# A change to a kernel

A Trainium2 kernel in Tile. Each change is traced through the code before it is run; then its result is given, and at the end why.

## The inputs

From the reference program:

~~~python
D_MODEL = 1024
BATCH = 1
SEQ = 2048
DEPTH = 2
GRID_W = 64
CTX_LEN = 256
N_MIXERS = 2
BLK = 128
WINDOW = 128
ROPE_BASE = 10000.0
EPS = 1e-6
NEG_INF = -1e30
A_HEADS = 16
A_KV_HEADS = 4
A_GROUP = A_HEADS // A_KV_HEADS
A_HEAD_DIM = 64
A_WIDTH = A_HEADS * A_HEAD_DIM
A_KV_WIDTH = A_KV_HEADS * A_HEAD_DIM
A_IN = A_WIDTH + 2 * A_KV_WIDTH + A_WIDTH
B_HEADS = 16
B_NOPE = 64
B_ROPE = 32
B_V = 64
B_Q_RANK = 256
B_KV_RANK = 128
B_WIDTH = B_HEADS * B_V
B_IN = B_Q_RANK + B_KV_RANK + B_ROPE + B_WIDTH
kernel_name = "hybrid_swa_sink_mla_dit_prefix"
_drawn_inputs = setup_inputs
def setup_inputs(seed: int = 0) -> dict:
    key = jax.random.key(seed)
    ks = jax.random.split(key, 24)
    f = jnp.float32
    D = D_MODEL
    def w(k, shape, fan_in):
        return jax.random.normal(k, shape, f) * fan_in ** -0.5
    def gain(k, n):
        return 1.0 + 0.02 * jax.random.normal(k, (n,), f)
    return {
        "x": jax.random.normal(ks[0], (BATCH, SEQ, D), f),
        "c": jax.random.normal(ks[1], (BATCH, D), f),
        "ctx": jax.random.normal(ks[2], (BATCH, CTX_LEN, D), f),
        "c_ctx": jax.random.normal(ks[3], (D,), f),
        "norm_g_0": gain(ks[4], D),
        "ada_w_0": w(ks[5], (D, 3 * D), D),
        "ada_b_0": 0.02 * jax.random.normal(ks[6], (3 * D,), f),
        "a_w_in_0": w(ks[7], (D, A_IN), D),
        "a_sinks_0": 0.5 * jax.random.normal(ks[8], (A_HEADS,), f),
        "a_w_o_0": w(ks[9], (A_WIDTH, D), A_WIDTH),
        "norm_g_1": gain(ks[10], D),
        "ada_w_1": w(ks[11], (D, 3 * D), D),
        "ada_b_1": 0.02 * jax.random.normal(ks[12], (3 * D,), f),
        "b_w_in_1": w(ks[13], (D, B_IN), D),
        "b_q_norm_1": gain(ks[14], B_Q_RANK),
        "b_w_uq_1": w(ks[15], (B_Q_RANK, B_HEADS * (B_NOPE + B_ROPE)), B_Q_RANK),
        "b_kv_norm_1": gain(ks[16], B_KV_RANK),
        "b_w_ukv_1": w(ks[17], (B_KV_RANK, B_HEADS * (B_NOPE + B_V)), B_KV_RANK),
        "b_w_o_1": w(ks[18], (B_WIDTH, D), B_WIDTH),
        "final_g": gain(ks[19], D),
    }
def setup_inputs(seed=0):
    import zlib
    import numpy as np
    out = dict(_drawn_inputs(seed))
    spreads = {}
    factors = {'norm_g_0': 8.0,
     'ada_b_0': 3.583,
     'a_sinks_0': 8.0,
     'norm_g_1': 8.0,
     'ada_b_1': 4.819,
     'b_q_norm_1': 8.0,
     'b_kv_norm_1': 8.0,
     'final_g': 2.824}
    for name, (base, spread) in spreads.items():
        noise = np.random.default_rng([zlib.crc32(name.encode()), seed]).standard_normal(out[name].shape)
        drawn = base * np.exp(spread * noise) if base else spread * noise
        out[name] = __import__('jax').numpy.asarray(drawn.astype(out[name].dtype))
    for name, factor in factors.items():
        out[name] = (out[name] * factor).astype(out[name].dtype)
    return out
~~~

## The kernel

This version passes the check below. Parts that the changes do not touch are left out, as marked.

~~~python
from contextlib import ExitStack
import concourse.bass as bass
import concourse.tile as tile
from concourse import mybir
from concourse.masks import make_identity
from concourse._compat import with_exitstack
F32 = mybir.dt.float32
F32R = mybir.dt.float32r
F16 = mybir.dt.float16
BF16 = mybir.dt.bfloat16
AF = mybir.ActivationFunctionType
ALU = mybir.AluOpType
AX = mybir.AxisListType
PSUM = bass.MemoryType.PSUM
DRAM = bass.MemoryType.DRAM
D = 1024
KT = 8
S = 2048
C = 256
T = S + C
NT = T // 128
# ... lines 22 to 24 left out
ET = mybir.EngineType
ORDERED = {ET.PE, ET.Activation, ET.DVE, ET.Pool}
@with_exitstack
def body(ctx: ExitStack, tc: tile.TileContext, x, c, ctxt, c_ctx, norm_g_0, ada_w_0, ada_b_0,
# ... lines 29 to 31 left out
    V, A, G, PE = nc.vector, nc.scalar, nc.gpsimd, nc.tensor
    def dma(out, in_, eng=None):
        f = [a.bitcast(F32) if a.dtype == F32R else a for a in (out, in_)]
        (eng or nc.sync).dma_start(out=f[0], in_=f[1])
    def mk(name, bufs=1, side="left", space=None):
        return tc.alloc_tile_pool(name=name, bufs=bufs, side=side, reuse_waits="tile",
                                  **({} if space is None else dict(space=space)))
# ... lines 39 to 41 left out
    const = ctx.enter_context(tc.tile_pool(name="const", bufs=1))
# ... lines 43 to 45 left out
    ident = const.tile([128, 128], F32, name="ident", tag="ident")
# ... lines 47 to 50 left out
    vinv = const.tile([128, 1], F32, name="vinv", tag="vinv")
    q2_d = [dtile(f"q2d{g}", [16, 128, 384], F32R) for g in range(NT // 3)]
    kk_d = dtile("kkd", [4, 128, 2, T], F32R)
    vv_d = [dtile(f"vvd{t}", [128, 256]) for t in range(NT)]
    ga_d = [dtile(f"gad{t}", [128, 8, 384]) for t in range(NT // 3)]
    x1_d = [dtile(f"x1d{t}", [128, D]) for t in range(NT)]
# ... lines 57 to 65 left out
        V.tensor_scalar(out=ms, in0=ss, scalar1=1.0 / n, scalar2=EPS, op0=ALU.mult, op1=ALU.add)
        r0 = pool.tile([128, 1], F32, name=name + "r", tag=name + "r")
        G.tensor_tensor(out=r0, in0=ms, in1=mhalf, op=ALU.pow)
        t = pool.tile([128, 1], F32, name=name + "t", tag=name + "t")
        V.tensor_tensor(out=t, in0=r0, in1=r0, op=ALU.mult)
        V.tensor_tensor(out=t, in0=t, in1=ms, op=ALU.mult)
        V.tensor_scalar(out=t, in0=t, scalar1=-0.5, scalar2=1.5, op0=ALU.mult, op1=ALU.add)
        V.tensor_tensor(out=t, in0=t, in1=r0, op=ALU.mult)
        return t
    def split_w(raw, h, l):
        G.tensor_scalar(out=h, in0=raw, scalar1=1.0, scalar2=0.0, op0=ALU.mult, op1=ALU.add)
        G.tensor_tensor(out=l, in0=raw, in1=h.bitcast(F32), op=ALU.subtract)
# ... lines 78 to 95 left out
        return pst_1.tile([128, 4, 128], F32, name="pt", tag="pt")
    def cond(pool):
        cs = pool.tile([16, 128], F32, name="cs", tag="cs", bufs=1)
        dma(out=cs[0:8], in_=c.rearrange("o (k p) -> (o k) p", p=128))
        dma(out=cs[8:16], in_=c_ctx.rearrange("(k p) -> k p", p=128))
        A.activation(out=cs, in_=cs, func=AF.Silu)
        p = bank()
        PE.transpose(out=p[:, 0, 0:16], in_=cs, identity=ident[0:16, 0:16])
        V.tensor_copy(out=silT, in_=p[:, 0, 0:16])
# ... lines 105 to 109 left out
        V.tensor_tensor(out=both[:, :, 2:4], in0=sil, in1=both[:, :, 0:2].bitcast(F32), op=ALU.subtract)
        V.tensor_copy(out=upper[:, :, 2:4], in_=zero.rearrange("p (k s) -> p k s", s=2))
# ... lines 112 to 119 left out
        dma(out=b[0:2].rearrange("p n c -> p (n c)"), in_=ada_b_0[0:2048].partition_broadcast(2), eng=A)
        dma(out=g.rearrange("p n c -> p (n c)"), in_=norm_g_0.partition_broadcast(4), eng=A)
# ... lines 122 to 140 left out
        V.tensor_tensor(out=row, in0=p[0:4, :], in1=row, op=ALU.add)
# ... lines 142 to 147 left out
        V.tensor_copy(out=cols, in_=p[:, :, 0:2])
        V.tensor_tensor(out=cols, in0=p[:, :, 2:4], in1=cols, op=ALU.add)
    ones = x_1.tile([128, 1], F32R, name="ones", tag="ones", bufs=1)
    V.tensor_scalar(out=ones, in0=ident[:, 0:1], scalar1=0.0, scalar2=1.0, op0=ALU.mult, op1=ALU.add)
    def ada1(layer, n):
        ada_w, ada_b, norm_g = ((ada_w_0, ada_b_0, norm_g_0), (ada_w_1, ada_b_1, norm_g_1))[layer]
        ns = slice(n * 512, (n + 1) * 512)
        hs = slice((n % 2) * 512, (n % 2 + 1) * 512)
        conds = range(2 if n < 4 or layer == 0 else 1)
        acc = [x_1.tile([128, 512], F32, name=f"adacc{s}", tag=f"adacc{s}", bufs=1) for s in conds]
# ... lines 158 to 167 left out
        dma(out=rows[:, 0, :], in_=ada_b[ns].unsqueeze(0))
# ... lines 169 to 186 left out
        V.tensor_reduce(out=m[:, 0:1], in_=vmx[:, 0], axis=AX.X, op=ALU.max)
        V.tensor_reduce(out=m[:, 1:2], in_=vmx[:, 1], axis=AX.X, op=ALU.min)
        V.tensor_scalar(out=m[:, 1:2], in0=m[:, 1:2], scalar1=-1.0, scalar2=None, op0=ALU.mult)
        V.tensor_tensor(out=m[:, 0:1], in0=m[:, 0:1], in1=m[:, 1:2], op=ALU.max)
        p = bank()
        PE.transpose(out=p[0:1, 0, :], in_=m[:, 0:1], identity=ident)
        r = small_1.tile([1, 128], F32, name="vr", tag="vr", bufs=1)
        V.reduce_max(out=r[:, 0:1], in_=p[0:1, 0, :], axis=AX.X)
        V.tensor_scalar(out=r[:, 0:1], in0=r[:, 0:1], scalar1=1e-30, scalar2=2.0 ** -14, op0=ALU.max, op1=ALU.mult)
        V.tensor_copy(out=r[:, 1:128], in_=r[:, 0:1].broadcast_to([1, 127]))
        p = bank()
        PE.transpose(out=p[:, 0, 0:1], in_=r, identity=ident[0:1, 0:1])
        V.tensor_copy(out=vinv, in_=p[:, 0, 0:1])
        V.reciprocal(out=vsc, in_=vinv)
    hts, tabs = {}, {}
    def modulated(g):
        xs = []
        def load(j):
            xt = work_1.tile([128, D], F32, name="xt", tag="xt", bufs=3)
# ... lines 206 to 217 left out
        def turned(k):
            if k == 0:
                hts[g] = [hp_1.tile([128, KT, 384], F32R, name=nm, tag=nm) for nm in ("hH", "hL")]
            hH, hL = hts[g]
            p = bank()
            for j in range(3):
                PE.transpose(out=p[:, j, :], in_=xs[j][:, k * 128:(k + 1) * 128], identity=ident)
            p = p.rearrange("p a b -> p (a b)")
            tmp = work_1.tile([128, 384], F32, name="tmp", tag="tmp")
            for s, lo, hi in ((1, 0, 256), (0, 256, 384)) if g == 0 else ((0, 0, 384),):
                ca, cb = [cols_0[:, i, k, s:s + 1] for i in (1, 0)]
                A.activation(out=hH[:, k, lo:hi], in_=p[:, lo:hi], func=AF.Identity, bias=cb, scale=ca)
                V.tensor_scalar(out=tmp[:, lo:hi], in0=p[:, lo:hi], scalar1=ca, scalar2=cb, op0=ALU.mult, op1=ALU.add)
            V.tensor_tensor(out=hL[:, k, :], in0=tmp, in1=hH[:, k, :].bitcast(F32), op=ALU.subtract)
        return ([lambda j=j: load(j) for j in range(3)] + [lambda j=j: norm(j) for j in range(3)]
                + [lambda k=k: turned(k) for k in range(KT)])
    COLS = (1024, 0, 512, 1536, 2048)
    ws = {}
    def weights(wi, ks, first=False):
        res = ws.setdefault(wi, {})
        for k in ks:
            raw = x_1.tile([128, 512], F32, name="wraw", tag="wraw", bufs=6)
            dma(out=raw, in_=a_w_in[k * 128:(k + 1) * 128, COLS[wi]:COLS[wi] + 512])
            H = wp_1.tile([128, 512], F32R, name="wH", tag="wH")
            L = wp_1.tile([128, 512], F32R, name="wL", tag="wL")
            if wi > 2:
                split_w(raw, H, L)
            elif first and k % 2 == 0:
                A.copy(out=H[:, 0:256].rearrange("p (w m e) -> p w m e", w=2, e=16),
                       in_=raw[:, 0:256].rearrange("p (m w e) -> p w m e", w=2, e=16))
                A.copy(out=H[:, 256:512], in_=raw[:, 256:512])
                V.tensor_tensor(out=L[:, 0:256].rearrange("p (w m e) -> p w m e", w=2, e=16),
                                in0=raw[:, 0:256].rearrange("p (m w e) -> p w m e", w=2, e=16),
                                in1=H[:, 0:256].rearrange("p (w m e) -> p w m e", w=2, e=16).bitcast(F32),
                                op=ALU.subtract)
                V.tensor_tensor(out=L[:, 256:512], in0=raw[:, 256:512], in1=H[:, 256:512].bitcast(F32),
                                op=ALU.subtract)
            else:
                for u in range(2):
                    us = slice(256 * u, 256 * u + 256)
                    if wi == 0 and u == 1:
                        split_w(raw[:, us], H[:, us], L[:, us])
                    else:
                        split_w(raw[:, us].rearrange("p (m w e) -> p w m e", w=2, e=16),
                                *[a[:, us].rearrange("p (w m e) -> p w m e", w=2, e=16) for a in (H, L)])
            res[k] = (H, L)
    def block(wi, g, c0):
        hH, hL = hts[g]
        wH, wL = [[ws[wi][k][i] for k in range(KT)] for i in range(2)]
        cs_ = slice(c0, c0 + 128)
# ... lines 268 to 273 left out
    def heads(wi, g, u):
        ps_ = []
        def fin():
            cs_, sn = [tabs[g][:, i, :] for i in range(2)]
            t = [work_1.tile([128, 2, 384], F32, name=f"rt{i}", tag=f"rt{i}") for i in range(2)]
            for w in range(2):
                V.tensor_tensor(out=t[0][:, w], in0=ps_[w], in1=cs_, op=ALU.mult)
                V.tensor_tensor(out=t[1][:, w], in0=ps_[1 - w], in1=sn, op=ALU.mult)
            for w, op in enumerate((ALU.subtract, ALU.add)):
                G.tensor_tensor(out=t[0][:, w], in0=t[0][:, w], in1=t[1][:, w], op=op)
            H = work_1.tile([128, 2, 384], F32R, name="qH", tag="qH")
            L = work_1.tile([128, 2, 384], F32R, name="qL", tag="qL")
            A.copy(out=H, in_=t[0])
            V.tensor_tensor(out=L, in0=t[0], in1=H.bitcast(F32), op=ALU.subtract)
# ... lines 288 to 296 left out
        def part(w):
            ps_.append(block(wi, g, 256 * u + 128 * w))
# ... lines 299 to 301 left out
    def values(g, j):
# ... lines 303 to 305 left out
        js = slice(j * 128, (j + 1) * 128)
# ... lines 307 to 312 left out
        A.copy(out=vv, in_=p)
        for i, op in enumerate((ALU.max, ALU.min)):
            V.tensor_reduce(out=vmx[:, i, t:t + 1], in_=p, axis=AX.X, op=op)
        dma(out=vv_d[t], in_=vv)
    def gate_part(wi, g, cb):
        p = block(wi, g, cb * 128)
        gs = x_1.tile([128, 384], F32, name="gs", tag="gs")
        A.activation(out=gs, in_=p, func=AF.Silu)
        dma(out=ga_d[g][:, (wi - 3) * 4 + cb, :], in_=gs)
    def project_in(wi, g):
        if wi == 0:
            return heads(0, g, 0) + [lambda j=j: values(g, j) for j in range(3)]
        if wi < 3:
            return heads(wi, g, 0) + heads(wi, g, 1)
        return [lambda cb=cb: gate_part(wi, g, cb) for cb in range(4)]
    def run(*lists):
        together(*[l for l in lists if l])
# ... lines 330 to 333 left out
    slots = []
# ... lines 335 to 350 left out
    for hf in range(2):
        g0 = 3 * hf
        for wi in range(5 - hf):
            for g in range(g0, g0 + 3):
# ... lines 355 to 357 left out
                if wi == 4 and g == g0 + 2:
                    side = modulated(g0 + 3)
                if g == g0 + 2:
                    weights((wi + 1) % 5, range(4))
                run(project_in(wi, g), side)
            weights((wi + 1) % 5, range(4, KT))
            if hf == 1 and wi == 0:
                value_scale()
            for ln in ADA[hf].get(wi, ()):
                ada1(*ln)
            if hf == 1 and wi == 2:
                rows_1 = small_1.tile([32, 128], F32, name="arows", tag="arows", bufs=1)
                for i in range(2):
                    dma(out=rows_1[16 * i:16 * i + 16], in_=ada_d[1][i, 0:2, :].rearrange("i (k p) -> (i k) p", p=128))
                p = bank()
                PE.transpose(out=p[:, 0, 0:32], in_=rows_1, identity=ident[0:32, 0:32])
                V.tensor_copy(out=cols_1.rearrange("p s i k -> p (s i k)"), in_=p[:, 0, 0:32])
    close(pst_1, small_1, work_1)
# ... lines 376 to 383 stand in the diff
    kws = [w0p_2.tile([128, 2, 384], F32R, name=f"kw{kv}", tag=f"kw{kv}") for kv in range(4)]
    sink = w0p_2.tile([128, 16], F32, name="sink", tag="sink")
# ... lines 386 to 405 stand in the diff
            wt.sort(key=lambda j: (j + 1) % 3)
        return dict(kv=kv, t=t, wt=wt, nw=len(wt) * 128, nk=len(wt) * 128 + 256)
    units = [unit(t, kv) for t in range(NT) for kv in range(4)]
    ogs, rest = {}, []
    def load_unit(u):
        kv, t, wt = u["kv"], u["t"], u["wt"]
        hs = slice(kv * 4, kv * 4 + 4)
        new = [] if not wt else wt if t in (NC_, NT - 1) else [t + 1]
        u["kw"] = kws[kv]
        for i, j in enumerate(new):
            o = (i if t == NT - 1 else (j + 1) % 3) * 128
# ... lines 417 to 521 stand in the diff
    def project(t):
        hold = {}
        ogH, ogL = ogs.pop(t)
        def part(nh, k):
            ns = slice(nh * 512, (nh + 1) * 512)
            if k == 0:
                hold["p"] = psy_2.tile([128, 512], F32, name="py", tag="py")
                if nh == 0:
                    if t in (0, NC_):
                        gates[0] = w1_2.tile([128, D], F32, name="gate", tag="gate")
                        dma(out=gates[0], in_=ada_d[0][1 if t == 0 else 0, 2].partition_broadcast(128))
                    hold["x"] = late_2.tile([128, D], F32, name="xt", tag="xt")
                    dma(out=hold["x"], in_=tok_src(t))
            p, xt = hold["p"], hold["x"]
            PE.matmul(p, ogH[:, k, :], woH[:, k, ns], start=(k == 0), stop=False)
            PE.matmul(p, ogH[:, k, :], woL[:, k, ns], start=False, stop=False)
            PE.matmul(p, ogL[:, k, :], woH[:, k, ns], start=False, stop=(k == KT - 1))
            if k < KT - 1:
                return
            y = late_2.tile([128, 512], F32, name="y", tag="y", bufs=1)
# ... lines 542 to 606 stand in the diff
    ckL = ckp.tile([128, T], F32R, name="ckL", tag="ckL")
    late_3 = mk("b1l")
    small_3 = mk("b1s", 2)
    work_3 = mk("b1k")
    w2_3 = mk("b1w2")
    wp_3 = mk("b1c")
    hp_3 = mk("b1h", 2)
    x2_3 = mk("b1x", 2)
    pst_3 = mk("b1pt", 3, space=PSUM)
    psm_3 = mk("b1pm", 3, space=PSUM)
    wH = w2_3.tile([128, KT, 416], F32R, name="wbH", tag="wbH")
    wL = w2_3.tile([128, KT, 416], F32R, name="wbL", tag="wbL")
    def split_in(raw, h, l, eng):
        A.copy(out=h, in_=raw)
        eng.tensor_tensor(out=l, in0=raw, in1=h.bitcast(F32), op=ALU.subtract)
    def gate_w(k):
        raw = raw_3[:, (k % 4) * 1024:(k % 4 + 1) * 1024]
        dma(out=raw, in_=b_w_in[k * 128:(k + 1) * 128, 416:1440])
        split_in(raw, wgH[:, k], wgL[:, k], G if k % 4 < 2 else V)
    def rope_k(dst, src, lt):
# ... lines 627 to 629 left out
        V.tensor_tensor(out=t1, in0=src, in1=csb[:, lt, :], op=ALU.mult)
        for w in range(2):
            V.tensor_tensor(out=v(t2)[:, :, w, :], in0=v(src)[:, :, 1 - w, :], in1=v(snb[:, lt, :])[:, :, w, :], op=ALU.mult)
        G.tensor_tensor(out=dst, in0=v(t1), in1=v(t2), op=ALU.add)
    grp = {}
    def fetch(t):
        xt = (x2_3 if t in (2, 3) else work_3).tile([128, D], F32, name="xt", tag="xt", bufs=2)
        dma(out=xt, in_=x1_d[t])
        grp["x", t] = xt
    def front(gi):
        st = {}
        def norm(j):
            t = 2 * gi + j
            ss = small_3.tile([128, 1], F32, name="ss", tag="ss")
            xt = st["x", j] = grp.pop(("x", t))
            junk = work_3.tile([128, D], BF16, name="junk", tag="junk")
            A.activation(out=junk, in_=xt, func=AF.Square, accum_out=ss)
            r = rstd(small_3, ss, D, "rs")
            A.activation(out=xt, in_=xt, func=AF.Copy, scale=r)
        def turned(u):
            if u == 0:
                if gi < NT // 2 - 1:
                    hb = hp_3.tile([128, 2, KT, 256], F32R, name="hb", tag="hb")
                else:
                    hb = pre_2.tile([128, 2, KT, 256], F32R, name="hb8", tag="pre")
                grp[gi] = [hb[:, 0], hb[:, 1]]
            hH, hL = grp[gi]
            p = pst_3.tile([128, 4, 128], F32, name="pt", tag="pt")
            for i in range(4):
                k = 2 * u + i // 2
                PE.transpose(out=p[:, i, :], in_=st["x", i % 2][:, k * 128:(k + 1) * 128], identity=ident)
            p = p.rearrange("p (k j) c -> p k (j c)", k=2)
            tmp = work_3.tile([128, 2, 256], F32, name="tmp", tag="tmp")
            s = 1 if gi == 0 else 0
            for i in range(2):
                k = 2 * u + i
                ca, cb = [cols_1[:, s, q, k:k + 1] for q in (1, 0)]
                A.activation(out=hH[:, k, :], in_=p[:, i], func=AF.Identity, bias=cb, scale=ca)
                V.tensor_scalar(out=tmp[:, i], in0=p[:, i], scalar1=ca, scalar2=cb, op0=ALU.mult, op1=ALU.add)
            us = slice(2 * u, 2 * u + 2)
            V.tensor_tensor(out=hL[:, us, :], in0=tmp, in1=hH[:, us, :].bitcast(F32), op=ALU.subtract)
            if u == 3 and 0 < gi < NT // 2 - 1:
                for j in range(2):
                    fetch(2 * gi + 2 + j)
        def proj(j, u):
            t = 2 * gi + j
            c0 = 0 if t >= NC_ else 256
            js = slice(j * 128, (j + 1) * 128)
# ... lines 678 to 688 left out
            for lo, hi in ((0, 256), (256, 384)):
# ... lines 690 to 693 left out
                A.activation(out=sq[:, 0:hi - lo], in_=p[:, lo:hi], func=AF.Square, accum_out=ssq)
                r = rstd(small_3, ssq, hi - lo, f"rq{lo}")
                V.scalar_tensor_tensor(out=cn[:, lo:hi], in0=p[:, lo:hi], scalar=r, in1=gqk[:, lo:hi],
                                       op0=ALU.mult, op1=ALU.mult)
# ... lines 698 to 702 left out
        def latents(j):
            t = 2 * gi + j
            ts = slice(t * 128, (t + 1) * 128)
            cn = st["cn", j]
            pc = pst_3.tile([128, 4, 128], F32, name="pt", tag="pt")
            if t >= NC_:
                for k in range(2):
                    PE.transpose(out=pc[:, k, :], in_=cn[:, k * 128:(k + 1) * 128], identity=ident)
            PE.transpose(out=pc[:, 2, :], in_=cn[:, 256:384], identity=ident)
            PE.transpose(out=pc[0:96, 3, :], in_=cn[:, 320:416], identity=ident)
            if t >= NC_:
# ... lines 714 to 716 left out
                A.copy(out=cqH, in_=pc[:, 0:2, :])
                V.tensor_tensor(out=cqL, in0=pc[:, 0:2, :], in1=cqH.bitcast(F32), op=ALU.subtract)
            A.copy(out=ckH[:, ts], in_=pc[:, 2, :])
            V.tensor_tensor(out=ckL[:, ts], in0=pc[:, 2, :], in1=ckH[:, ts].bitcast(F32), op=ALU.subtract)
            krs = late_3.tile([32, 2, 128], F32R, name="krs", tag="krs")
            A.copy(out=krs[:, 0, :], in_=pc[64:96, 3, :])
            V.tensor_tensor(out=krs[:, 1, :], in0=pc[64:96, 3, :], in1=krs[:, 0, :].bitcast(F32),
                            op=ALU.subtract)
            dma(out=krh_d[:, ts], in_=krs[:, 0, :])
            dma(out=krl_d[:, ts], in_=krs[:, 1, :])
        def query(p, c0):
            cqH, cqL = st["cq"]
            cs_ = slice(c0, c0 + 128)
# ... lines 730 to 733 left out
        def q_nope(b):
# ... lines 735 to 738 left out
            A.copy(out=st["qn"][:, b % 2, :], in_=p)
# ... lines 740 to 742 left out
        def q_rope(r):
# ... lines 744 to 750 left out
            V.tensor_tensor(out=t[0], in0=p, in1=st["tab"][:, 0:1, :].broadcast_to([128, 2, 256]), op=ALU.mult)
# ... lines 752 to 764 left out
    def gates_of(gi):
        hH, hL = grp[gi]
        st = {}
        def part(cb, u):
# ... lines 769 to 776 left out
            if u == 1:
                gs = wk_3.tile([128, 256], F32, name="gs", tag="gs", bufs=2)
# ... lines 779 to 785 left out
        dma(out=g2, in_=b_kv_norm.rearrange("(p o) -> p o", o=1))
        V.tensor_tensor(out=g2, in0=g2, in1=g2, op=ALU.mult)
        wv = work_3.tile([128, 16, 64], F32, name="wv", tag="xt", bufs=2)
        dma(out=wv, in_=b_w_ukv.rearrange("p (h w d) -> p h w d", w=2, d=64)[:, :, 1, :])
        wv = wv.rearrange("p h d -> p (h d)")
        A.activation(out=wv, in_=wv, func=AF.Square)
# ... lines 792 to 795 left out
        V.tensor_scalar(out=sc, in0=p[:, 0:8], scalar1=1e-30, scalar2=None, op0=ALU.max)
        G.tensor_tensor(out=sc, in0=sc, in1=mhalf.broadcast_to([128, 8]), op=ALU.pow)
        V.tensor_scalar(out=sc, in0=sc, scalar1=2.0 ** 14 / 128.0 ** 0.5, scalar2=None, op0=ALU.mult)
        dma(out=svb_d.rearrange("(j p) -> p j", p=128), in_=sc)
        r = small_3.tile([128, 8], F32, name="sr", tag="sr", bufs=1)
        V.reciprocal(out=r, in_=sc)
# ... lines 802 to 813 left out
    dma(out=csb, in_=cos_b.rearrange("(t p) d -> p t d", p=128))
    dma(out=snb, in_=sin_b.rearrange("(t p) d -> p t d", p=128))
    gqk = wp_3.tile([128, 384], F32, name="gqk", tag="gqk")
    dma(out=gqk[:, 0:256], in_=b_q_norm.partition_broadcast(128))
    dma(out=gqk[:, 256:384], in_=b_kv_norm.partition_broadcast(128))
    u_raw = raw_3[:, 0:3072].rearrange("p (k n) -> p k n", n=1536)
    for i in range(2):
        dma(out=u_raw[:, i], in_=b_w_uq[i * 128:(i + 1) * 128, :])
# ... lines 822 to 833 left out
    for i in range(2):
        raw = u_raw[:, i].rearrange("p (h d) -> p h d", d=96)
# ... lines 836 to 851 left out
    LAG = 4
# ... lines 853 to 860 left out
        dma(out=kT[i][0][64:96, :], in_=krh_d)
        dma(out=kT[i][1][64:96, :], in_=krl_d)
    wu = {}
    def wu_steps(j):
        st = {}
        def load():
            st["raw"] = wu_4.tile([128, 4, 2, 64], F32, name="wuraw", tag="wuraw", bufs=1)
# ... lines 868 to 871 left out
            G.tensor_tensor(out=st["raw"][:, :, 1, :], in0=st["raw"][:, :, 1, :], in1=st["sb"], op=ALU.mult)
# ... lines 873 to 896 left out
        dma(out=kT[1][i][0:64, ks], in_=stash[64 * i:64 * i + 64, ks], eng=A)
    vts = {}
    def gen_v(j, t, p):
# ... lines 900 to 904 left out
        vt = (vpB if j % 2 else vpA).tile([128, 4, 128], F16, name="vt", tag="vt")
# ... lines 906 to 913 left out
            p = pss_4.tile([128, 512], F32, name="pS", tag="pS") if i % 3 else rbank()
# ... lines 915 to 932 left out
    def score(u, i):
        h, b = u["h"], u["b"]
        qH, qL = qs_[h, b // 4][0:2]
        kH, kL = kT[h % 2]
        bs = slice((b % 4) * 128, (b % 4 + 1) * 128)
        if i == 0:
            u["s"] = sp_4.tile([128, T], F32, name="s", tag="s")
            u["mx"] = small_4.tile([128, 4], F32, name="mx", tag="mx")
        s, mx = u["s"], u["mx"]
        k0, kn = KCH[i]
        ks = slice(k0, k0 + kn)
        if i == 0:
            u["p"] = pss_4.tile([128, 1024], F32, name="pA", tag="pA", bufs=1)
        p = u["p"][:, i * 512:i * 512 + 512] if i < 2 else pss_4.tile([128, 512], F32, name="pS", tag="pS")[:, 0:kn]
        PE.matmul(p, qH[:, bs], kH[:, ks], start=True, stop=False)
        PE.matmul(p, qH[:, bs], kL[:, ks], start=False, stop=False)
        PE.matmul(p, qL[:, bs], kH[:, ks], start=False, stop=True)
        if i == 0:
            return
        if i == 1:
            p, ks = u["p"], slice(0, 1024)
        V.tensor_scalar(out=s[:, ks], in0=p, scalar1=1.0, scalar2=None, op0=ALU.mult, op1=ALU.max,
                        accum_out=mx[:, i - 1:i])
    def maximum(u):
        m = u["m"] = small_4.tile([128, 1], F32, name="m", tag="m")
        V.reduce_max(out=m, in_=u["mx"], axis=AX.X)
        V.tensor_scalar(out=m, in0=m, scalar1=-SC, scalar2=PS, op0=ALU.mult, op1=ALU.add)
    sums = {}
    def expo(u):
        s, b = u["s"], u["b"]
        if b % 4 == 0:
            sums[u["h"], b // 4] = small_4.tile([128, 4], F32, name="sm", tag="sm")
        sm = sums[u["h"], b // 4]
        A.activation(out=s, in_=s, func=AF.Exp, bias=u["m"], scale=SC, accum_out=sm[:, b % 4:b % 4 + 1])
    def halves(u):
        s = u["s"]
        u["pT"] = work_4.tile([128, 2, NT, 128], F16, name="pT", tag="pT", bufs=4)
        hl = work_4.tile([128, 2, T - NP0], F16, name="hl", tag="hl", bufs=2)
        A.copy(out=hl[:, 0], in_=s[:, NP0:T])
        nc.sync.dma_start_transpose(out=u["pT"][:, 0, NP:NT], in_=hl[:, 0])
        G.tensor_tensor(out=hl[:, 1], in0=s[:, NP0:T], in1=hl[:, 0], op=ALU.subtract)
        nc.sync.dma_start_transpose(out=u["pT"][:, 1, NP:NT], in_=hl[:, 1])
    def turn(u):
        u["pt"] = []
        for r in range(2):
            p = pst_4.tile([128, 3, 128], F32, name="pt", tag="pt")
            for i in range(3):
                k0 = (3 * r + i) * 128
                PE.transpose(out=p[:, i, :], in_=u["s"][:, k0:k0 + 128], identity=ident)
            u["pt"].append(p)
    def turned(u, w):
        for r in range(2):
            ph, pl = [u["pT"][:, i, 3 * r:3 * r + 3] for i in range(2)]
            if w == 0:
                A.copy(out=ph, in_=u["pt"][r])
            else:
                V.tensor_tensor(out=pl, in0=u["pt"][r], in1=ph, op=ALU.subtract)
    outs, gts = {}, {}
    def load_gate(h, ch):
        gt = gts[h, ch] = work_4.tile([128, 256], F32, name="gt", tag="gt", bufs=4)
        for w in range(2):
            dma(out=gt[64 * w:64 * w + 64, :], in_=gb_d[2 * ch + w][h % 2 * 64:h % 2 * 64 + 64, h // 2, :],
                eng=A)
    def value(u, t):
        h, b = u["h"], u["b"]
        if t == 0:
            u["acc"] = psv_4.tile([128, 2, 128], F32, name="pV", tag="pV")
        PE.matmul(u["acc"], vts[h // 4, t][:, h % 4, :], u["pT"][:, :, t], start=(t == 0), stop=(t == NT - 1))
        if h % 4 == 3 and b == 15 and h < 15:
            vts.pop((h // 4, t))
    def gather(u):
# ... lines 1004 to 1009 left out
        acc = u["acc"]
        V.tensor_reduce(out=x[:, b % 4], in_=acc.rearrange("p w q -> p q w"), axis=AX.X, op=ALU.add)
        if b % 4 == 3:
            sm = sums[h, b // 4]
# ... lines 1014 to 1020 left out
        A.copy(out=g["l"][64 * w:64 * w + 64], in_=g["x"][64 - 64 * w:128 - 64 * w, 2 * w:2 * w + 2])
    def join(u):
        h, b = u["h"], u["b"]
        if b % 2 == 0:
            return
        g = outs[h, b // 4]
        w = b % 4 // 2
        ws_ = slice(64 * w, 64 * w + 64)
        if w:
            rb = g["rb"] = work_4.tile([128, 2, 2, 64], F32, name="rb", tag="rb", bufs=1)
            rs = sums.pop((h, b // 4))
            G.tensor_copy(out=rb, in_=rs.rearrange("p (w x) -> p x w", w=2).unsqueeze(3).broadcast_to([128, 2, 2, 64]))
        G.tensor_tensor(out=g["o"][ws_], in0=g["x"][ws_, 2 * w:2 * w + 2], in1=g["l"][ws_], op=ALU.add)
    def norms(u):
        h, b = u["h"], u["b"]
        if b % 4 != 3:
            return
        g = outs[h, b // 4]
        gt = g["gt"] = gts.pop((h, b // 4))
        pR = rbank()
        for i in range(2):
            PE.transpose(out=pR[:, i * 128:(i + 1) * 128], in_=g["rb"][:, i].rearrange("p w d -> p (w d)"), identity=ident)
        V.scalar_tensor_tensor(out=gt, in0=pR[:, 0:256], scalar=inv[:, h:h + 1], in1=gt, op0=ALU.mult, op1=ALU.mult)
    def gated(u):
        h, b = u["h"], u["b"]
        if b % 4 != 3:
            return
        g = outs[h, b // 4]
        G.tensor_tensor(out=g["gt"], in0=g["o"].rearrange("p x q -> p (x q)"), in1=g["gt"], op=ALU.mult)
# ... lines 1050 to 1055 left out
        dma(out=ob_d[b // 4][r0:r0 + 64, h // 2, :].rearrange("d (w q) -> w d q", w=2), in_=g["gt"], eng=A)
# ... lines 1057 to 1069 left out
    wraw = {}
    def wo_load(q):
        wraw[q] = x_5.tile([128, 512], F32, name="woraw", tag="woraw")
        dma(out=wraw[q], in_=b_w_o[q // 2 * 128:q // 2 * 128 + 128, q % 2 * 512:q % 2 * 512 + 512])
    def wo_split(q, w):
        h, l = [t[:, q // 2, q % 2 * 512:q % 2 * 512 + 512] for t in (woH_5, woL_5)]
        if w == 0:
            A.copy(out=h, in_=wraw[q])
        else:
            G.tensor_tensor(out=l, in0=wraw.pop(q), in1=h.bitcast(F32), op=ALU.subtract)
    units = [dict(h=h, b=b) for h in range(16) for b in range(16)]
    nu = len(units)
# ... lines 1082 to 1088 left out
    def out_steps(lt, pool, extra):
# ... lines 1090 to 1102 left out
        def part(q, k):
# ... lines 1104 to 1126 left out
            for i in range(2 if len(cuts) > 3 else 1):
                hs = slice(i * 512, (i + 1) * 512) if len(cuts) > 3 else slice(0, D)
# ... lines 1129 to 1134 left out
    def step(n):
        us, ue, ut, uv = at(n), at(n - 1), at(n - 2), at(n - LAG)
        ug, uj, ud = at(n - LAG - 1), at(n - LAG - 2), at(n - LAG - 3)
# ... lines 1138 to 1177 left out
        for _ in range(min(4, len(tail))):
# ... lines 1179 to 1191 left out
        for _ in range(min(4, len(tail))):
# ... lines 1193 to 1215 left out
        for _ in range(min(4, len(tail))):
# ... lines 1217 to 1233 left out
    for nm, src in (("gate", ada_d[1][0, 2]), ("fg", final_g)):
        box[nm] = in_5.tile([128, D], F32, name=nm, tag=nm)
# ... lines 1236 to 1251 left out
def _constants():
# ... lines 1253 to 1264 left out
    for i, f in enumerate((np.cos, np.sin)):
        rot[:, i, C:] = np.tile(f(rows["a"]).astype(np.float32).T, (4, 1))
# ... lines 1267 to 1276 left out
def kernel(**inputs):
# ... lines 1278 to 1288 left out
    for name, a in arrays.items():
        args.append(nc.dram_tensor(name, a.shape, _mybir.dt.from_np(a.dtype), kind="ExternalInput").ap())
    args.append(nc.dram_tensor("out_0_dram", (1, S, D), F32, kind="ExternalOutput").ap())
# ... lines 1292 to 1295 left out
~~~

## The check

Each version is built for the chip and then run in the instruction-level simulator with its race detector on. The run must end, and the outputs must be finite and agree with the reference within bounds. A version can fail by a data race, a semaphore race, a deadlock, NaN or inf, wrong values, a read of memory that it has not written, or a refusal by the build. The simulator fills memory that was never written with NaN and refuses most reads of bytes that still belong to an earlier tile. Tile gives a tile its slot at its first write; tiles of one tag take their slots in the order in which the code first writes them, while other ready work may be reordered; a deadlock over slots is found when the kernel is built.

## Change 1, to the kernel above

~~~diff
--- before.py
+++ after.py
@@ -376,8 +376,7 @@
     late2_2 = mk("a2v", 2)
     w0p_2 = mk("a2c")
     small_2 = mk("a2s", 3)
-    work_2 = mk("a2k", 2)
-    pss_2 = mk("a2ps", 4, space=PSUM)
+    pss_2 = mk("a2ps", 2, space=PSUM)
     kc = w0p_2.tile([128, 4, 2, 256], F32R, name="kc", tag="kc")
     for kv in range(4):
         dma(out=kc[:, kv], in_=kk_d[kv, :, :, 0:C])
@@ -386,20 +385,23 @@
     dma(out=sink, in_=a_sinks.partition_broadcast(128))
     sink8 = w0p_2.tile([128, 16], F32, name="sink8", tag="sink8")
     V.tensor_scalar(out=sink8, in0=sink, scalar1=8.0, scalar2=None, op0=ALU.mult)
-    msk = w0p_2.tile([128, 640], F32, name="msk", tag="msk")
-    dma(out=msk, in_=mask)
-    vals = {}
+    msk = w0p_2.tile([128, 3, 640], F32, name="msk", tag="msk")
+    V.memset(msk[:, :, 0:C], 0.0)
+    for r in range(3):
+        dma(out=msk[:, r, C:640], in_=mask[:, 128 * r:128 * r + 384])
+    vals, raws = {}, {}
     def load_v(t):
-        raw = late2_2.tile([128, 4, 64], F32, name="vraw", tag="vraw", bufs=2)
-        dma(out=raw.rearrange("p h d -> p (h d)"), in_=vv_d[t])
+        raws[t] = late2_2.tile([128, 4, 64], F32, name="vraw", tag="vraw", bufs=3)
+        dma(out=raws[t].rearrange("p h d -> p (h d)"), in_=vv_d[t])
         if t < NC_:
-            dst = late2_2.tile([128, 4, 128], F16, name=f"vc{t}", tag=f"vc{t}", bufs=1)
+            vals[t] = late2_2.tile([128, 4, 128], F16, name=f"vc{t}", tag=f"vc{t}", bufs=1)
         else:
-            dst = late2_2.tile([128, 4, 128], F16, name="vt", tag="vt", bufs=6)
+            vals[t] = late2_2.tile([128, 4, 128], F16, name="vt", tag="vt", bufs=6)
+    def split_v(t):
+        raw, dst = raws.pop(t), vals[t]
         A.activation(out=dst[:, :, 0:64], in_=raw, func=AF.Copy, scale=vsc)
         V.scalar_tensor_tensor(out=dst[:, :, 64:128], in0=raw, scalar=vsc, in1=dst[:, :, 0:64],
                                op0=ALU.mult, op1=ALU.subtract)
-        vals[t] = dst
     def unit(t, kv):
         wt = [j for j in range(t - 1, t + 2) if t >= NC_ and NC_ <= j < NT]
         if t < NT - 1:
@@ -417,105 +419,111 @@
             dma(out=kws[kv][:, :, o:o + 128], in_=kk_d[kv, :, :, j * 128:(j + 1) * 128])
         u["q2"] = w0p_2.tile([128, 4, 128], F32R, name="q2", tag="q2", bufs=3)
         dma(out=u["q2"], in_=q2_d[t // 3][hs, :, (t % 3) * 128:(t % 3 + 1) * 128].rearrange("h p t -> p h t"), eng=A)
-        u["mx"] = small_2.tile([128, 4, 2], F32, name="mx", tag="mx")
-        u["s"] = [None] * 4
         for j in wt if kv == 0 else []:
             if j not in vals:
                 load_v(j)
     def load_gate(u):
         kv, t = u["kv"], u["t"]
-        u["gt"] = late2_2.tile([128, 2, 128], F32, name="gt", tag="gt", bufs=2)
+        u["gt"] = late2_2.tile([128, 2, 128], F32, name="gt", tag="gt", bufs=4)
         dma(out=u["gt"], in_=ga_d[t // 3][:, 2 * kv:2 * kv + 2, (t % 3) * 128:(t % 3 + 1) * 128])
+    def sinks(u):
+        hs = slice(u["kv"] * 4, u["kv"] * 4 + 4)
+        u["s"] = work_2.tile([128, 4, 641], F32, name="s4", tag="s4")
+        u["mx"] = small_2.tile([128, 4, 2], F32, name="mx", tag="mx")
+        for o in (u["s"][:, :, u["nk"]:u["nk"] + 1], u["mx"][:, :, 1:2]):
+            G.tensor_copy(out=o, in_=sink8[:, hs].unsqueeze(2))
     def score(u, g):
-        nw, nk, kv, wt = u["nw"], u["nk"], u["kv"], u["wt"]
-        q2, mx = u["q2"], u["mx"]
-        if g % 2 == 0:
-            u["sp", g // 2] = work_2.tile([128, 2, 640], F32, name="s4", tag="s4", bufs=5)
-        s = u["s"][g] = u["sp", g // 2][:, g % 2]
+        nw, nk, kv, wt, q2 = u["nw"], u["nk"], u["kv"], u["wt"], u["q2"]
+        p = pss_2.tile([128, 1024], F32, name="pS", tag="pS")
+        PE.matmul(p[:, C:512], q2[:, g, :], kc[:, kv, 0, :], start=True, stop=False)
+        PE.matmul(p[:, C:512], q2[:, g, :], kc[:, kv, 1, :], start=False, stop=True)
+        r = 0
         if nw:
             kw = u["kw"]
-            p = pss_2.tile([128, 512], F32, name="pS", tag="pS")
-            PE.matmul(p[:, 0:nw], q2[:, g, :], kw[:, 0, 0:nw], start=True, stop=False)
-            PE.matmul(p[:, 0:nw], q2[:, g, :], kw[:, 1, 0:nw], start=False, stop=True)
-            m0 = (wt[0] - u["t"] + 1) * 128
-            assert all((wt[i] - u["t"] + 1) % 3 == (m0 // 128 + i) % 3 for i in range(len(wt)))
-            V.tensor_tensor_reduce(out=s[:, 0:nw], in0=p[:, 0:nw], in1=msk[:, m0:m0 + nw], op0=ALU.add, op1=ALU.max,
-                                   scale=1.0, scalar=-3e38, accum_out=mx[:, g, 0:1])
-        if g % 2:
-            p = pss_2.tile([128, 2, 256], F32, name="pS", tag="pS")
-            for w in range(2):
-                gw = g - 1 + w
-                PE.matmul(p[:, w], q2[:, gw, :], kc[:, kv, 0, :], start=True, stop=False)
-                PE.matmul(p[:, w], q2[:, gw, :], kc[:, kv, 1, :], start=False, stop=True)
-            for w in range(2):
-                gw = g - 1 + w
-                V.tensor_scalar(out=u["sp", g // 2][:, w, nw:nk], in0=p[:, w], scalar1=1.0, scalar2=None,
-                                op0=ALU.mult, op1=ALU.max, accum_out=mx[:, gw, 1:2])
+            PE.matmul(p[:, 512:512 + nw], q2[:, g, :], kw[:, 0, 0:nw], start=True, stop=False)
+            PE.matmul(p[:, 512:512 + nw], q2[:, g, :], kw[:, 1, 0:nw], start=False, stop=True)
+            r = wt[0] - u["t"] + 1
+            assert all((wt[i] - u["t"] + 1) % 3 == (r + i) % 3 for i in range(len(wt)))
+        V.tensor_tensor_reduce(out=u["s"][:, g, 0:nk], in0=p[:, C:C + nk], in1=msk[:, r, 0:nk], op0=ALU.add, op1=ALU.max,
+                               scale=1.0, scalar=-3e38, accum_out=u["mx"][:, g, 0:1])
     def maxima(u):
-        hs = slice(u["kv"] * 4, u["kv"] * 4 + 4)
-        mx = u["mx"]
         u["nm"] = nm = small_2.tile([128, 4], F32, name="nm", tag="nm")
-        if u["nw"]:
-            V.tensor_tensor(out=nm, in0=mx[:, :, 0], in1=mx[:, :, 1], op=ALU.max)
-            V.tensor_tensor(out=nm, in0=nm, in1=sink8[:, hs], op=ALU.max)
-        else:
-            V.tensor_tensor(out=nm, in0=mx[:, :, 1], in1=sink8[:, hs], op=ALU.max)
+        V.tensor_reduce(out=nm, in_=u["mx"], axis=AX.X, op=ALU.max)
         V.tensor_scalar(out=nm, in0=nm, scalar1=-0.125, scalar2=PS, op0=ALU.mult, op1=ALU.add)
-        u["sm"] = small_2.tile([128, 4], F32, name="sm", tag="sm")
-        u["es"] = es_ = small_2.tile([128, 4], F32, name="es", tag="es")
-        V.tensor_tensor(out=es_, in0=sink[:, hs], in1=nm, op=ALU.add)
-    def expo(u, g):
-        nk, s = u["nk"], u["s"][g]
-        A.activation(out=s[:, 0:nk], in_=s[:, 0:nk], func=AF.Exp, bias=u["nm"][:, g:g + 1],
-                     scale=0.125, accum_out=u["sm"][:, g:g + 1])
-    def sums(u):
-        sm, es_ = u["sm"], u["es"]
-        A.activation(out=es_, in_=es_, func=AF.Exp)
-        V.tensor_tensor(out=sm, in0=sm, in1=es_, op=ALU.add)
-        V.reciprocal(out=sm, in_=sm)
+    def expo(u):
+        u["sm"] = small_2.tile([128, 4], F32, name="sm", tag="sm", bufs=4)
+        for g in range(4):
+            s = u["s"][:, g, 0:u["nk"] + 1]
+            A.activation(out=s, in_=s, func=AF.Exp, bias=u["nm"][:, g:g + 1], scale=0.125, accum_out=u["sm"][:, g:g + 1])
     def halves(u):
-        nh = u["nk"]
-        hl = mid_2.tile([128, 4 * 2 * 640], F16, name="hl", tag="hl")[:, 0:8 * nh]
-        h4 = hl.rearrange("p (g w k) -> p g w k", g=4, w=2)
-        for w in range(2):
-            gs = slice(2 * w, 2 * w + 2)
-            A.copy(out=h4[:, gs, 0], in_=u["sp", w][:, :, 0:nh])
-            G.tensor_tensor(out=h4[:, gs, 1], in0=u["sp", w][:, :, 0:nh], in1=h4[:, gs, 0], op=ALU.subtract)
-        n = nh // 128
-        ht = mid_2.tile([128, 4 * 2 * 5, 128], F16, name="ht", tag="ht")[:, 0:8 * n]
-        nc.sync.dma_start_transpose(out=ht, in_=hl)
-        u["ht"] = ht.rearrange("p (g w k) q -> p g w k q", g=4, w=2)
+        nw, s = u["nw"], u["s"]
+        if not nw:
+            return
+        i = units.index(u) % 2 * 3072
+        hl = hls[:, i:i + 8 * nw]
+        hd = mid_2.tile([128, 8 * 3, 128], F16, name="hd", tag="hd", bufs=3)[:, 0:8 * nw // 128]
+        u["hd"] = hd.rearrange("p (w g k) q -> p w g k q", w=2, g=4)
+        h4 = hl.rearrange("p (w g k) -> p w g k", w=2, g=4)
+        n = nw // 32
+        A.copy(out=h4[:, 0], in_=s[:, :, C:C + nw])
+        nc.sync.dma_start_transpose(out=hd[:, 0:n], in_=hl[:, 0:4 * nw])
+        G.tensor_tensor(out=h4[:, 1], in0=s[:, :, C:C + nw], in1=h4[:, 0], op=ALU.subtract)
+        nc.sync.dma_start_transpose(out=hd[:, n:2 * n], in_=hl[:, 4 * nw:8 * nw])
+    def turn(u):
+        u["hp"] = mid_2.tile([128, 2, 4, 2, 128], F16, name="hp", tag="hp")
+        u["pt"] = []
+        for r in range(2):
+            p = pst_2.tile([128, 2, 2, 128], F32, name="pT", tag="pT")
+            for g in range(2):
+                for k in range(2):
+                    PE.transpose(out=p[:, g, k], in_=u["s"][:, 2 * r + g, k * 128:(k + 1) * 128], identity=ident)
+            u["pt"].append(p)
+            A.copy(out=u["hp"][:, 0, 2 * r:2 * r + 2], in_=p)
+    def turned(u):
+        for r in range(2):
+            ph, pl = [u["hp"][:, w, 2 * r:2 * r + 2] for w in range(2)]
+            V.tensor_tensor(out=pl, in0=u["pt"][r], in1=ph, op=ALU.subtract)
     def value(u, i):
-        wt, kv, t = u["wt"], u["kv"], u["t"]
+        wt, kv = u["wt"], u["kv"]
         n = len(wt) + 2
+        if i >= n:
+            return
         if i == 0:
             u["acc"] = psv_2.tile([128, 512], F32, name="pV", tag="pV")
-        acc = u["acc"]
-        vs = vals[(wt + [0, 1])[i]][:, kv, :]
-        ph, pl = [u["ht"][:, :, w, i, :] for w in range(2)]
-        PE.matmul(acc, vs, ph, start=(i == 0), stop=False)
-        PE.matmul(acc, vs, pl, start=False, stop=(i == n - 1))
-        if i < n - 1:
-            return
-        pr_ = pst_2.tile([128, 4, 128], F32, name="pT", tag="pT")
+        vs = vals[([0, 1] + wt)[i]][:, kv, :]
+        for w in range(2):
+            PE.matmul(u["acc"], vs, u["hp"][:, w, :, i, :] if i < 2 else u["hd"][:, w, :, i - 2, :],
+                      start=(i == 0 and w == 0), stop=(i == n - 1 and w == 1))
+    def norms(u):
+        V.reciprocal(out=u["sm"], in_=u["sm"])
         rb = late2_2.tile([128, 4, 64], F32, name="rb", tag="rb", bufs=1)
-        V.tensor_copy(out=rb, in_=u["sm"].unsqueeze(2).broadcast_to([128, 4, 64]))
+        A.copy(out=rb, in_=u["sm"].unsqueeze(2).broadcast_to([128, 4, 64]))
+        u["rb"] = rb
+    def norms_2(u):
+        rb, gt = u["rb"], u["gt"]
+        pr_ = pst_2.tile([128, 2, 2, 128], F32, name="pT", tag="pT")
         for j in range(2):
-            PE.transpose(out=pr_[:, j, :], in_=rb[:, 2 * j:2 * j + 2, :].rearrange("p g d -> p (g d)"), identity=ident)
-        gt = u["gt"]
-        V.scalar_tensor_tensor(out=gt, in0=pr_[:, 0:2], scalar=vinv, in1=gt, op0=ALU.mult, op1=ALU.mult)
-        tl = late2_2.tile([64, 2, 2, 128], F32, name="tl", tag="tl", bufs=1)
-        V.tensor_copy(out=tl, in_=acc[64:128, :].rearrange("p (j w q) -> p j w q", w=2, q=128))
-        ah = acc[0:64, :].rearrange("p (j w q) -> p j w q", w=2, q=128)
-        o = late2_2.tile([128, 2, 128], F32, name="u", tag="u", bufs=1)
+            PE.transpose(out=pr_[:, 0, j, :], in_=rb[:, 2 * j:2 * j + 2, :].rearrange("p g d -> p (g d)"), identity=ident)
+        V.scalar_tensor_tensor(out=gt, in0=pr_[:, 0], scalar=vinv, in1=gt, op0=ALU.mult, op1=ALU.mult)
+    def lower(u):
+        u["tl"] = late2_2.tile([64, 2, 2, 128], F32, name="tl", tag="tl", bufs=1)
+        A.copy(out=u["tl"], in_=u["acc"][64:128, :].rearrange("p (j w q) -> p j w q", w=2, q=128))
+    def join(u):
+        ah = u["acc"][0:64, :].rearrange("p (j w q) -> p j w q", w=2, q=128)
+        u["o"] = late2_2.tile([128, 2, 128], F32, name="u", tag="u", bufs=3)
         for w in range(2):
-            V.tensor_tensor(out=o[64 * w:64 * w + 64], in0=ah[:, :, w, :], in1=tl[:, :, w, :], op=ALU.add)
-        G.tensor_tensor(out=o, in0=o, in1=gt, op=ALU.mult)
-        if kv == 0:
+            V.tensor_tensor(out=u["o"][64 * w:64 * w + 64], in0=ah[:, :, w, :], in1=u["tl"][:, :, w, :], op=ALU.add)
+    def gated(u):
+        G.tensor_tensor(out=u["o"], in0=u["o"], in1=u["gt"], op=ALU.mult)
+    def split_o(u, w):
+        kv, t = u["kv"], u["t"]
+        if kv == 0 and w == 0:
             ogs[t] = [late_2.tile([128, 8, 128], F32R, name=nm, tag=nm) for nm in ("ogH", "ogL")]
         ogH, ogL = [a[:, kv * 2:kv * 2 + 2, :] for a in ogs[t]]
-        A.copy(out=ogH, in_=o)
-        V.tensor_tensor(out=ogL, in0=o, in1=ogH.bitcast(F32), op=ALU.subtract)
+        if w == 0:
+            A.copy(out=ogH, in_=u["o"])
+            return
+        G.tensor_tensor(out=ogL, in0=u["o"], in1=ogH.bitcast(F32), op=ALU.subtract)
         if kv == 3:
             project(t)
     gates = {}
@@ -542,65 +550,118 @@
             V.tensor_tensor(out=y, in0=p, in1=gates[0][:, ns], op=ALU.mult)
             G.tensor_tensor(out=xt[:, ns], in0=y, in1=xt[:, ns], op=ALU.add)
             if nh == 1:
-                dma(out=x1_d[t], in_=xt)
+                stores.append(lambda: dma(out=x1_d[t], in_=xt))
         rest.extend(lambda nh=nh, k=k: part(nh, k) for nh in range(2) for k in range(KT))
-    def wo_part(k):
-        raw = late_2.tile([128, D], F32, name="woraw", tag="xt")
-        dma(out=raw, in_=a_w_o[k * 128:(k + 1) * 128, :])
+    stores, wos_ = [], {}
+    def wo_load(k):
+        wos_[k] = late_2.tile([128, D], F32, name="woraw", tag="xt")
+        dma(out=wos_[k], in_=a_w_o[k * 128:(k + 1) * 128, :])
+    def wo_split(k):
+        raw = wos_.pop(k)
         A.copy(out=woH[:, k], in_=raw)
         G.tensor_tensor(out=woL[:, k], in0=raw, in1=woH[:, k].bitcast(F32), op=ALU.subtract)
     nu = len(units)
-    NE = 2
-    def stage(n, i):
-        us = units[n] if n < nu else None
-        ue = units[n - 1] if 0 < n <= nu else None
-        ux = units[n - 2] if 1 < n <= nu + 1 else None
-        uv = units[n - 3] if n > 2 else None
-        if i == 0 and n + 1 < nu:
+    def at_0(n):
+        return units[n] if 0 <= n < nu else None
+    def stage(n):
+        us, ue, ut, uv = [at_0(n - d) for d in range(4)]
+        ua, ug, up = [at_0(n - d) for d in (4, 5, 6)]
+        def parts(m):
+            for _ in range(m if n > 8 else 0):
+                if rest:
+                    rest.pop(0)()
+        todo_, stores[:] = stores[:], []
+        if n + 1 < nu:
             load_unit(units[n + 1])
-        if i == 0 and 2 <= n < nu + 2:
-            load_gate(units[n - 2])
-        nv = len(uv["wt"]) + 2 if uv else 0
-        if ux and i == 0:
-            sums(ux)
-            halves(ux)
-        if us and i < 4:
-            score(us, i)
-        if ue and i < 4:
-            expo(ue, i)
-        if uv and 1 <= i <= nv:
-            value(uv, i - 1)
-        if us and i == 4:
+        if ut:
+            load_gate(ut)
+        for f in todo_:
+            f()
+        if n < KT:
+            wo_load(n)
+        if 0 < n <= KT:
+            wo_split(n - 1)
+        for j in [j for j, r in ready.items() if r <= n]:
+            ready.pop(j)
+            split_v(j)
+        for j in raws:
+            ready.setdefault(j, n + 2)
+        if us:
+            sinks(us)
+        if ug:
+            gated(ug)
+        if up:
+            split_o(up, 1)
+        if ua:
+            lower(ua)
+        if ue:
+            expo(ue)
+        if uv:
+            turned(uv)
+            norms(uv)
+        if us:
+            score(us, 0)
+        if ua:
+            norms_2(ua)
+            join(ua)
+        parts(1)
+        if us:
+            score(us, 1)
+        if ue:
+            halves(ue)
+        if ut:
+            turn(ut)
+        parts(1)
+        if uv:
+            value(uv, 0)
+        if us:
+            score(us, 2)
+        if uv:
+            value(uv, 1)
+        parts(1)
+        if ug:
+            split_o(ug, 0)
+        if us:
+            score(us, 3)
             maxima(us)
-        if rest and 1 <= i <= 4 and (n > 6 or i < 3):
-            with tc.high_priority(offset=-200):
-                rest.pop(0)()
-        if uv and i == 5:
-            uv.clear()
+        if uv:
+            value(uv, 2)
+        parts(1 if len(rest) < 24 else 2)
+        if uv:
+            value(uv, 3)
+            value(uv, 4)
+    ready = {}
     load_unit(units[0])
     load_v(0)
     load_v(1)
-    run([f for g in range(3, 6) for f in project_in(4, g)], [lambda n=n, i=i: stage(n, i) for n in range(NE) for i in range(6)])
+    for j in list(raws):
+        split_v(j)
+    run([f for g in range(3, 6) for f in project_in(4, g)])
     close(psm_1, hp_1, x_1, wp_1)
+    work_2 = mk("a2k", 3)
     mid_2 = mk("a2m", 2)
     pre_2 = mk("a2p", 1, "right")
     w1_2 = mk("a2w", 1, "right")
     late_2 = mk("a2l", 2, "right")
-    pst_2 = mk("a2pt", 1, space=PSUM)
-    psv_2 = mk("a2pv", 2, space=PSUM)
+    pst_2 = mk("a2pt", 2, space=PSUM)
+    psv_2 = mk("a2pv", 1, space=PSUM)
     psy_2 = mk("a2py", 1, "right", PSUM)
     woH = w1_2.tile([128, KT, D], F32R, name="woH", tag="woH")
     woL = w1_2.tile([128, KT, D], F32R, name="woL", tag="woL")
-    rest.extend(lambda k=k: wo_part(k) for k in range(KT))
-    for n in range(NE, nu + 3):
-        if n == nu - 8:
-            raw_3 = pre_2.tile([128, 4096], F32, name="wraw", tag="pre")
-            wb_raw = raw_3[:, 0:KT * 416].rearrange("p (k n) -> p k n", n=416)
-            for i in range(2):
-                dma(out=wb_raw[:, 4 * i:4 * i + 4],
-                    in_=b_w_in[i * 512:(i + 1) * 512, 0:416].rearrange("(k p) n -> p k n", p=128))
-        for i in range(6):
-            stage(n, i)
+    raw_3 = pre_2.tile([128, 4096], F32, name="wraw", tag="pre")
+    hls = raw_3.bitcast(F16)
+    with tc.manual_schedule(engines=ORDERED | {ET.SP}):
+        for n in range(nu + 7):
+            if n == nu + 2:
+                wb_raw = raw_3[:, 0:KT * 416].rearrange("p (k n) -> p k n", n=416)
+                for i in range(2):
+                    dma(out=wb_raw[:, 4 * i:4 * i + 4],
+                        in_=b_w_in[i * 512:(i + 1) * 512, 0:416].rearrange("(k p) n -> p k n", p=128))
+            stage(n)
+        while rest:
+            rest.pop(0)()
+    for f in stores:
+        f()
     close(mid_2, work_2, small_2, w0p_2, late2_2, psv_2, pst_2, pss_2)
     ckp = mk("ckp")
     ckH = ckp.tile([128, T], F32R, name="ckH", tag="ckH")
~~~

### Trace

1. The hunks, in order.
 - `work_2` moves later with 3 bufs. `pss_2` has 2 bufs.
 - `msk` becomes [128,3,640].
 - `load_v` is split into a load and `split_v`; `vraw` has 3 bufs.
 - `gt` has 4 bufs. `sinks` puts a sink column into `s4` [128,4,641] and `mx`.
 - `score` uses one two-bank `pS`, context keys first.
 - `halves` stages F16 in `hls`, a view of `raw_3`. Context keys go through PE (`turn`, `turned`, `hp`).
 - `value`, `norms`, `norms_2`, `lower`, `join`, `gated` and `split_o` are separate stages.
 - Stores are deferred, and `wo_load` and `wo_split` are staged.
 - `stage(n)` runs after the projections under `manual_schedule` with SP ordered.

2. Does `score` read unwritten PSUM? PE writes `p[:, C:512]` (bank one, 256 columns) and `p[:, 512:512+nw]` (bank two). The reader takes `p[:, C:C + nk]` with nk = nw+256, so 256 to 512+nw: exactly the written columns. For t<2, nw=0 and the read ends at 512. The Trainium skill (Advanced Engine Details and Errata) says one instruction may read several PSUM banks. Each matmul stays in one bank.

3. Mask. Row r holds `mask[:, 128*r:128*r+384]`; r=2 ends at 640, the old width. Columns 0:256 come from `V.memset`. The code sets r as `wt[0]-t+1`, so the offset equals the old `m0`. With nw=0, r=0 and only zeros are read. Key order in `s` is context then window, and `vals[([0, 1] + wt)[i]]` follows the same order.

4. Sink arithmetic. `sink8` is 8·sink; exp(0.125·8·sink + nm) equals the removed `es`. Column `nk` lies outside the TTR output `0:nk` and inside `0:nk+1` of `expo`, so the accumulated sum includes it. `mx` column 1 is the sink and column 0 the TTR maximum, for nw=0 too. Later reads, `C:C+nw` and 0:256, exclude the sink.

5. PSUM banks: `pS` 2×2, `pT` 2, `pV` 1, `py` 1: eight. Earlier, beside `psm_1`, `pss_2` still takes four.

6. SBUF bytes in the closing part.
 - `late_2` 26624; `w1_2` 69632; `pre` 16384.
 - `w0p_2`: 8192+12288+128+7680+6144 = 34432.
 - `late2_2`: 3072+2048+6144+4096+1024+2048+3072 = 21504.
 - `s4`: 3×10272 = 30816. `mid_2`: 18432+8192 = 26624.
 The sum is 226016. The old one, with `work_2` 25600 and `mid_2` 40960, is 224896 and builds, so the limit cannot be 208 KiB here. Against 224 KiB (229376), 3360 bytes remain for `small_2` (about 320) and `const`, whose contents are partly left out; `ident` is 512. Growth is about 1 KiB. It probably fits, but cannot be closed exactly.

7. Slot lifetimes, for unit m.
 - `q2`: loaded at stage m-1, read at m, three bufs.
 - `s4`: first write m, last read `turn` at m+2, reuse at m+3.
 - `hd`: m+1 to m+3, reuse at m+4. `hp`: m+2 to m+3, reuse at m+4.
 - `gt`: m+2 to m+5, reuse at m+6. `sm`: m+1 to m+3, four bufs.
 - `u`: m+4 to m+6, reuse at m+7.
 - `pV`: written at m+3; `lower` and `join` at m+4 stand before that stage's `value(uv, 0)`.
 - `pT`: a stage first reads both old tiles in `turned`, then makes one in `norms_2` and two in `turn`. Each takes a slot whose readers stand earlier.

8. `rb` has one buffer. Stage n calls `norms(uv)` (unit n-3, new `rb`) before `norms_2(ua)` (unit n-4, reads the old `rb`). Is that a cycle? The ACT copy waits for the PE transposes of the old `rb`, which follow `score(us, 0)` on PE. That score needs `q2` and `kw`, issued at stage n-1, and a `pS` slot freed by V at stage n-1. The transposes also need a `pT` slot, freed by ACT's `hp` copy at n-1 and V's `turned` at n. V reaches `turned` after at most `split_v`, whose ACT half precedes the `rb` copy. Nothing on this path waits for the ACT copy, so ACT stalls and resumes. With order kept per engine, as `engines=` names them, there is no cycle; the Trainium skill does not say how the builder treats this.

9. Values loading. At stage 7, unit 8 (t=2) loads j=2,3; `ready` becomes 9; `split_v` runs at 9; `value` first reads them at 11. j=4: load 11, split 13, read 15. Three `vraw` bufs hold. `vt` for j=8 is written at 29; j=2 was last read at 18. Context values are split before the loop.

10. Window halves. `hls` has 8192 F16 elements; units use offset 0 or 3072, at most 3072 long: end 6144. The view relies on `bitcast` from 4 to 2 bytes scaling the width, which no printed line shows. `units.index(u)`: equality differs at `kv` or `t` before any tile is compared, so the index is right. For nw=384, n=12; the transposes fill `hd[:,0:12]` and `[12:24]`, matching `(w g k)`. Both are issued from SP, one stream, so the skill's two-stream corruption does not arise. `wb_raw` overwrites at n=74, after the last `halves` at 72; the same tile gives the write-after-read wait.

11. Output. `project(0)` is queued in stage 9, after `wo_split(7)` at 8. Four parts a stage drain 16 in stages 9 to 12; `ogH` for t=2 first writes at 13, so two bufs suffice. `gate` is replaced at 17, after t=1 ends at 16. `xt` is stored at 13; two bufs. At the end, `project(17)` comes at 77, eight parts run in 77 and 78, eight in the `while`, and `stores` is emptied afterwards. The lambda holds that call's `t` and `xt`.

12. Operands and names. GpSimd gets only SBUF operands (`sinks`, `split_o`, `halves`, `gated`). PSUM reads in `lower`, `turn` and `join` are on ACT or V, with one PSUM input each. F16 writes go to SBUF. Functions redefined later (`turned`, `join`, `norms`) are rebound only after the last `stage`. `ready`, `hls` and `work_2` are set before the loop. Closing `mid_2, work_2, small_2` matches the new allocation order.

13. Weighing: no data or value error followed from any step. What remains is the tight space sum, the widening `bitcast`, and the single `rb`. The riskiest new access is the rewrite of `rb` before its old reader in code order, closed by the PE path to `norms_2`, which needs nothing from the stalled ACT copy. A pass is forecast.

Verdict before the run: it passes the check (chance of passing: 73 in 100).

### Result

The version passed the check. It also gave the right result on a Trainium2 chip.

## Why change 1 passed

A near version deadlocked:

~~~text
DeadlockException: Deadlock detected!
Tile gt_6366 (needed by I-6367, InstDMACopy from kernel.py::35) is waiting for a slot of tag 'gt' (without tag= or offset=, a tile's tag is its name) of pool 'a2v' (bufs=4); all of that tag's slots are held by gt_6150, gt_6186, gt_6235, gt_6298.
Tile pT_6292 (needed by I-6293, InstMatmult from kernel.py::506) is waiting for a slot of tag 'pT' (without tag= or offset=, a tile's tag is its name) of pool 'a2pt' (bufs=2); all of that tag's slots are held by pT_6264, pT_6270.
If the tiles on a line above must be live at the same time, raise bufs= for their tag or give some of them another tag.
[cut]
~~~

From that version to this one:

~~~diff
--- before.py
+++ after.py
@@ -511,5 +511,5 @@
     def join(u):
         ah = u["acc"][0:64, :].rearrange("p (j w q) -> p j w q", w=2, q=128)
-        u["o"] = late2_2.tile([128, 2, 128], F32, name="u", tag="u", bufs=2)
+        u["o"] = late2_2.tile([128, 2, 128], F32, name="u", tag="u", bufs=3)
         for w in range(2):
             V.tensor_tensor(out=u["o"][64 * w:64 * w + 64], in0=ah[:, :, w, :], in1=u["tl"][:, :, w, :], op=ALU.add)
@@ -574,6 +574,6 @@
         if n + 1 < nu:
             load_unit(units[n + 1])
-        if ue:
-            load_gate(ue)
+        if ut:
+            load_gate(ut)
         for f in todo_:
             f()
@@ -603,4 +603,5 @@
             score(us, 0)
         if ua:
+            norms_2(ua)
             join(ua)
         parts(1)
@@ -626,5 +627,4 @@
         if uv:
             value(uv, 2)
-            norms_2(uv)
         parts(1 if len(rest) < 24 else 2)
         if uv:
@@ -659,4 +659,6 @@
                         in_=b_w_in[i * 512:(i + 1) * 512, 0:416].rearrange("(k p) n -> p k n", p=128))
             stage(n)
+        while rest:
+            rest.pop(0)()
     for f in stores:
         f()
~~~

The place that could break most easily is tag `pT`, two slots, on engines whose order is kept. `turn(ut)` makes two tiles that are released only by `turned(uv)` one stage later. In this version `turned(uv)` stands first, then `norms_2(ua)` takes one freed slot. `turn(ut)` takes the other, and then the slot that `norms_2`'s V instruction has released.

In the near version `norms_2(uv)` stood after `value(uv, 2)`, behind `turn(ut)`. Its PE transpose needed a third `pT` tile. The two holders wait for the next stage's `turned` on V, which stands behind `norms_2`'s own `V.scalar_tensor_tensor`, and that waits for the transpose. This closes a cycle from the code and fits the message: `pT_6292`, needed by an `InstMatmult`, with both slots held by `pT_6264` and `pT_6270` (likely `turn`'s pair).

The message's `gt` line is likely downstream. With `load_gate(ue)` a gate lived from stage m+1 to `gated` at m+5, so a fifth load stood before the `gated` that frees a slot. Loading from `ut` makes it four units. Whether `gt` alone would deadlock is not run. The rule, slots against per-engine order, comes from the code and the message.

The trace in hindsight. The forecast was right. Step 7 decided it: "A stage first reads both old tiles in `turned`, then makes one in `norms_2` and two in `turn`" is the order that the near version lacked; its `gt` span, m+2 to m+5 over four slots, recounts too. Step 6 recounts to 226016 and 224896 bytes; steps 9 to 11 recount as well. Step 13 ranked `rb` as riskiest, while the near run points to `pT`. The result settles the doubts left open: the space sum of step 6, which rested partly on left-out contents of `const`; the widening `bitcast` of step 10, which no printed line shows; and the single `rb` of step 8.

To carry over. When a software-pipelined loop is put under a fixed per-engine order, check for each tag that the instruction freeing a slot does not stand, on its engine, behind one that waits for the tile needing that slot.
